# A change to a kernel

A Trainium2 kernel in Tile for eight cores. Each change is traced through the code before it is run; then its result is given, and at the end why.

## The inputs

From the reference program:

~~~python
D_MODEL = 1024
BATCH = 1
SEQ = 2048
DEPTH = 1
D_SSM = D_MODEL
SSM_HEAD_DIM = 64
SSM_HEADS = D_SSM // SSM_HEAD_DIM
SSM_GROUPS = 2
SSM_STATE = 128
CONV_WIDTH = 5
CHUNK = 128
D_XBC = D_SSM + 2 * SSM_GROUPS * SSM_STATE
ATTN_HEAD_DIM = 64
ATTN_HEADS = D_MODEL // ATTN_HEAD_DIM
ATTN_KV_HEADS = 4
D_ATTN = ATTN_HEADS * ATTN_HEAD_DIM
D_KV = ATTN_KV_HEADS * ATTN_HEAD_DIM
WINDOW = 128
BLOCK = 128
D_MIX = D_SSM + D_ATTN
D_FF = 4 * D_MODEL
EPS = 1e-6
IN_SIZES = (D_SSM, D_XBC, 2 * SSM_HEADS, D_ATTN, D_KV, D_KV)
D_IN = sum(IN_SIZES)
IN_OFFSETS = tuple(int(o) for o in np.cumsum(IN_SIZES)[:-1])
kernel_name = "hybrid_ssd_swa_encoder_layer"
_drawn_inputs = setup_float32
def setup_float32(seed: int = 0) -> dict:
    key = jax.random.key(0)
    ks = jax.random.split(key, 18)
    f32 = jnp.float32
    nrm = lambda k, shape, scale: jax.random.normal(k, shape, f32) * scale
    gain = lambda k, shape: 1.0 + 0.05 * jax.random.normal(k, shape, f32)
    dt0 = jnp.exp(jax.random.uniform(ks[5], (DEPTH, 2, SSM_HEADS), f32,
                                     jnp.log(1e-3), jnp.log(1e-1)))
    dt_bias = dt0 + jnp.log(-jnp.expm1(-dt0))
    a_log = jnp.log(jax.random.uniform(ks[6], (DEPTH, 2, SSM_HEADS), f32, 1.0, 16.0))
    return {
        "x": nrm(ks[0], (BATCH, SEQ, D_MODEL), 1.0),
        "norm_mix_pre": gain(ks[1], (DEPTH, D_MODEL)),
        "w_in": nrm(ks[2], (DEPTH, D_MODEL, D_IN), D_MODEL ** -0.5),
        "conv_w": nrm(ks[3], (DEPTH, CONV_WIDTH, D_XBC), CONV_WIDTH ** -0.5),
        "conv_b": nrm(ks[4], (DEPTH, D_XBC), 0.01),
        "dt_bias": dt_bias,
        "a_log": a_log,
        "d_skip": gain(ks[7], (DEPTH, SSM_HEADS)),
        "ssm_norm": gain(ks[8], (DEPTH, D_SSM)),
        "attn_sink": nrm(ks[9], (DEPTH, ATTN_HEADS), 0.5),
        "w_out": nrm(ks[10], (DEPTH, D_MIX, D_MODEL), D_MIX ** -0.5),
        "norm_mix_post": gain(ks[11], (DEPTH, D_MODEL)),
        "norm_mlp_pre": gain(ks[12], (DEPTH, D_MODEL)),
        "w_up": nrm(ks[13], (DEPTH, D_MODEL, D_FF), D_MODEL ** -0.5),
        "w_down": nrm(ks[14], (DEPTH, D_FF, D_MODEL), D_FF ** -0.5),
        "norm_mlp_post": gain(ks[15], (DEPTH, D_MODEL)),
    }
def setup_float32(seed=0):
    import zlib
    import numpy as np
    out = dict(_drawn_inputs(seed))
    spreads = {}
    factors = {'conv_b': 4.877, 'd_skip': 3.48, 'attn_sink': 8.0}
    for name, (base, spread) in spreads.items():
        noise = np.random.default_rng([zlib.crc32(name.encode()), seed]).standard_normal(out[name].shape)
        drawn = base * np.exp(spread * noise) if base else spread * noise
        out[name] = __import__('jax').numpy.asarray(drawn.astype(out[name].dtype))
    for name, factor in factors.items():
        out[name] = (out[name] * factor).astype(out[name].dtype)
    return out
def setup_inputs():
    return {k: jnp.asarray(v).astype(jnp.bfloat16) for k, v in setup_float32(0).items()}
~~~

## The kernel

This version passes the check below. Parts that the changes do not touch are left out, as marked.

~~~python
import numpy as np
import ml_dtypes
import concourse.bass as bass
import concourse.tile as tile
from concourse import mybir
from concourse.libnrt import PhysicalAddress, get_dma_mask_from_physical, logical_to_physical_core_id
AF = mybir.ActivationFunctionType
OP = mybir.AluOpType
BF = mybir.dt.bfloat16
FH = mybir.dt.float16
F32 = mybir.dt.float32
EPS = 1e-6
D = 1024
NH = 16
def input_shard_spec():
    return {}
def _consts():
    i = np.arange(128)
    le = (i[:, None] <= i[None, :]).astype(np.float64)
    ge = (i[:, None] >= i[None, :]).astype(np.float64)
    lt = (i[:, None] < i[None, :]).astype(np.float64)
    gt = (i[:, None] > i[None, :]).astype(np.float64)
# ... lines 23 to 41 left out
class Plan:
    def __init__(self, engines, slots):
        self.free = dict(engines)
        self.slots = {k: [[0.0] * n, 0] for k, n in slots.items()}
        self.steps = []
    def add(self, name, eng, dur, deps, fn, acq=(), rel=(), pri=50, at=0.0):
        self.steps.append(dict(name=name, eng=eng if isinstance(eng, tuple) else (eng,), dur=dur, deps=deps, fn=fn,
                               acq=acq, rel=rel, pri=pri, at=at))
        return name
    def run(self):
        end, held = {}, {}
        known = {st_["name"] for st_ in self.steps}
        left = sorted(self.steps, key=lambda st_: st_["pri"])
        order = []
        while left:
            best = None
            for st_ in left:
                if any(d not in end for d in st_["deps"]):
                    assert all(d in known for d in st_["deps"]), st_["deps"]
                    continue
                slot_t, ok = 0.0, True
                for tag, key in st_["acq"]:
                    ring, n = self.slots[tag]
                    v = ring[n % len(ring)]
                    if v is None:
                        ok = False
                        break
                    slot_t = max(slot_t, v + 0.1)
                if not ok:
                    continue
                for k, e in enumerate(st_["eng"]):
                    dep_t = max([st_["at"]] + [end[d][0] + (0.2 if end[d][1] != e else 0.06) for d in st_["deps"]])
                    dur = st_["dur"][k] if isinstance(st_["dur"], tuple) else st_["dur"]
                    start = max(self.free[e], dep_t, slot_t)
                    key = (round(start / 0.15), st_["pri"], start + dur)
                    if best is None or key < best[0]:
                        best = (key, start, dur, e, st_)
            assert best is not None, [st_["name"] for st_ in left]
            _, start, dur, e, st_ = best
            left.remove(st_)
            self.free[e] = start + dur
            end[st_["name"]] = (start + dur, e)
            for tag, key in st_["acq"]:
                ring, n = self.slots[tag]
                ring[n % len(ring)] = None
                held[key] = (tag, n % len(ring))
                self.slots[tag][1] = n + 1
            for key in st_["rel"]:
                tag, n = held.pop(key)
                self.slots[tag][0][n] = start + dur
            order.append((start, len(order), e, st_))
        for start, _, e, st_ in order:
            st_["fn"](e)
        return order
def kernel(tc, ins, outs):
    nc = tc.nc
    V, S, G, T = nc.vector, nc.scalar, nc.gpsimd, nc.tensor
# ... lines 99 to 105 left out
    wp = st.enter_context(tc.tile_pool(name="w", bufs=6))
    cp = st.enter_context(tc.tile_pool(name="const", bufs=1))
    ps = st.enter_context(tc.psum_pool(name="ps", bufs=8))
    NB = {"pj": 2, "s": 2, "pt": 2, "sd": 2}
    def psum(tag, shape, dt=F32, name="ps"):
        return ps.tile(shape, dt, name=name, tag=tag, bufs=NB[tag])
    def flat(ap):
        return ap.rearrange("p a b -> p (a b)")
    p_small = st.enter_context(tc.tile_pool(name="small", bufs=4))
    p1c = ExitStack()
    p1 = p1c.enter_context(tc.tile_pool(name="p1", bufs=1))
    p1r = p1c.enter_context(tc.tile_pool(name="p1r", bufs=2))
    wi, wo, wu, wd = ins["w_in"][0], ins["w_out"][0], ins["w_up"][0], ins["w_down"][0]
    def w_load(src, n, name, after=None):
        k = src.shape[0] // 128
        t = wp.tile([128, k, n], BF, name=name, tag="w")
        dm = nc.sync.dma_start(out=t[:], in_=src.rearrange("(c p) n -> p c n", p=128))
        if after is not None:
            tc.add_manual_dep(dm.ins, after.ins.name, mybir.DependencyInfo(mybir.DependencyClass.Sync, mybir.DependencyReason.DATA),
                              reason="weights behind the state exchange")
        return t
    hT = p1.tile([128, 8, 512], BF, name="hT")
    pid = nc.sync.partition_id()
    x = ins["x"]
    def k2tile(shape, name, dt=BF):
        return p1.tile(shape, dt, name=name, tag="k2", bufs=9)
    xt = [k2tile([128, D], f"x{j}") for j in range(4)]
    offs = [(pid * 256 + 1920) % 2048, pid * 256, pid * 256 + 128, (pid * 256 + 256) % 2048]
    vec = cp.tile([84, 128], BF, name="vec")
    nc.scalar.dma_start(out=vec[0:8, :], in_=ins["norm_mix_pre"][0].rearrange("(c p) -> c p", p=128))
    cb = cp.tile([128, 128], BF, name="cb")
# ... lines 137 to 140 left out
    flag = cp.tile([128, 20], F32, name="flag")
# ... lines 142 to 145 left out
    w_dt = cp.tile([128, 8, 32], BF, name="w_dt")
# ... lines 147 to 152 left out
    def bc_load(name, ap, n, dt=BF):
        t = cp.tile([128, n], dt, name=name)
        nc.sync.dma_start(out=t[:], in_=ap.partition_broadcast(128))
        return t
    dtb = bc_load("dtb", ins["dt_bias"][0].rearrange("a h -> (a h)"), 32)
    alg = bc_load("alg", ins["a_log"][0].rearrange("a h -> (a h)"), 32)
    ch = cp.tile([128, 640], FH, name="ch")
    nc.sync.dma_start(out=ch[:], in_=ch_d[:, :])
    gt_h, lt_h, le_h, ge_h, ones_h = (ch[:, 128 * i:128 * i + 128] for i in range(5))
    cbr = cp.tile([12, 128], BF, name="cbr")
    nc.sync.dma_start(out=cbr[:], in_=ins["conv_b"][0].rearrange("(c p) -> c p", p=128))
    dskb = cp.tile([128, 8], BF, name="dskb")
# ... lines 165 to 168 left out
    dist = cp.tile([128, 2, 384], BF, name="dist")
# ... lines 170 to 176 left out
    vecT = cp.tile([128, 84], F32, name="vecT")
    V.tensor_copy(vecT[:], vps[:])
    nmix, nssm, nmlp = vecT[:, 0:8], vecT[:, 68:76], vecT[:, 76:84]
    cwh = cp.tile([128, 60], F32, name="cwh")
    V.tensor_scalar(cwh[:], vecT[:, 8:68], 0.5, None, op0=OP.mult)
    def rstd_of(ss, name, scale=1.0 / D, eps=EPS, n=1):
        v = p_small.tile([128, n], F32, name=name + "v", tag="rs_v")
        V.tensor_scalar(v[:], ss, scale, eps, op0=OP.mult, op1=OP.add)
        r = p_small.tile([128, n], F32, name=name + "r", tag="rs_r")
        G.tensor_tensor(r[:], v[:], nhalf[:, 0:n], op=OP.pow)
        return r
    hts = [k2tile([128, D], f"h{j}") for j in range(4)]
    for pair in ((1, 2), (0, 3)):
        for j in pair:
            ss = p_small.tile([128, 1], F32, name=f"ss{j}", tag="ss")
            junk = p1r.tile([128, D], BF, name=f"junk{j}", tag="r2", bufs=3)
            if j in (1, 0):
                S.activation(junk[:], xt[j][:], AF.Square, accum_out=ss[:])
            else:
                V.scalar_tensor_tensor(junk[:], xt[j][:], 1.0, xt[j][:], op0=OP.mult, op1=OP.mult, accum_out=ss[:])
            r = rstd_of(ss[:], f"rx{j}")
            if j in (0, 3):
# ... lines 199 to 219 left out
    qT = p1.tile([128, 8, 256], BF, name="qT")
    def q_proj(i):
        pp = psum("pj", [128, 256], F32, f"qps{i}")
        for c in range(8):
            T.matmul(pp[:], w_q[i // 4][:, c, 128 * (i % 4):128 * (i % 4) + 128], hT[:, c, 128:384], start=c == 0, stop=c == 7)
        S.activation(qT[:, i, :], pp[:], AF.Copy, scale=flag[:, 4 + i:5 + i])
    for i in range(4):
        q_proj(i)
    u = p1.tile([128, 2, 32], F32, name="u")
    V.tensor_tensor(u[:], dps[:], dtb[:].unsqueeze(1).to_broadcast([128, 2, 32]), op=OP.add)
    au = p1.tile([128, 2, 32], F32, name="au")
# ... lines 231 to 233 left out
    dt = p1.tile([128, 2, 32], F32, name="dt")
    V.scalar_tensor_tensor(dt[:], u[:], 0.0, au[:], op0=OP.max, op1=OP.add)
    aexp = p1.tile([128, 32], F32, name="aexp")
    S.activation(aexp[:], alg[:], AF.Exp)
    dA0 = p1.tile([128, 2, 32], F32, name="dA0")
    V.scalar_tensor_tensor(dA0[:], dt[:], -1.0, aexp[:].unsqueeze(1).to_broadcast([128, 2, 32]), op0=OP.mult, op1=OP.mult)
    dA = p1.tile([128, 2, 32], FH, name="dA")
    V.tensor_scalar(dA[:], dA0[:], -60000.0, None, op0=OP.max)
    dAf = p1.tile([128, 2, 32], F32, name="dAf")
    V.tensor_copy(dAf[:], dA[:])
    nsnk = p1.tile([128, NH], F32, name="nsnk")
    V.tensor_scalar(nsnk[:], snk[:], -1.0, None, op0=OP.mult)
    dec = p1.tile([128, 2, 96], F32, name="dec")
# ... lines 247 to 254 left out
    wfb = p1.tile([128, 2, 32], F32, name="wfb")
    V.tensor_tensor(wfb[:], dec[:, :, 32:64], dt[:], op=OP.mult)
    mixT = cp.tile([128, 16, 256], BF, name="mixT")
    bcn = p1.tile([128, 4, 256], BF, name="bcn")
    xs = p1.tile([128, 8, 256], BF, name="xs")
    kT = p1.tile([128, 4, 512], BF, name="kT")
    vt = p1.tile([128, 4, 4, 65], BF, name="vt")
# ... lines 262 to 278 left out
    class Att:
        def __init__(self, c, g):
            self.c, self.g = c, g
            self.sp, self.sb, self.tp = {}, {}, {}
        def score(self, j):
            c, g, h = self.c, self.g, 4 * self.g + j
            if j == 0:
                self.nm = p1r.tile([128, 4], F32, name=f"nm{c}{g}", tag="nm")
                self.P = p1r.tile([128, 4, 384], BF, name=f"P{c}{g}", tag="P", bufs=2)
            hs = slice(64 * (h % 2), 64 * (h % 2) + 64)
            self.sp[j] = psum("s", [128, 384], F32, f"sp{c}{h}")
            T.matmul(self.sp[j][:], qT[hs, h // 2, 128 * c:128 * c + 128], kT[hs, g, 128 * c:128 * c + 384], start=True, stop=True)
        def prob(self, j):
            c, g, h = self.c, self.g, 4 * self.g + j
            slope = 2.0 ** (-8.0 * (h + 1) / NH)
            sb = p1r.tile([128, 384], F32, name=f"sb{c}{h}", tag="sb", bufs=2)
            V.tensor_tensor_reduce(sb[:], self.sp[j][:], dist[:, c, :], -slope, nsnk[:, h:h + 1], OP.add, OP.min, self.nm[:, j:j + 1])
            self.sb[j] = sb
        def expo(self, j):
            S.activation(self.P[:, j, :], self.sb[j][:], AF.Exp, bias=self.nm[:, j:j + 1], scale=-1.0)
        def sink_a(self):
            c, g = self.c, self.g
            self.es = p1r.tile([128, 4], F32, name=f"es{c}{g}", tag="es")
            V.tensor_tensor(self.es[:], self.nm[:], snk[:, 4 * g:4 * g + 4], op=OP.add)
        def sink_e(self):
            S.activation(self.es[:], self.es[:], AF.Exp)
        def turn_t(self, jj):
            c, g = self.c, self.g
            if jj == 0:
                self.PT = p1r.tile([128, 4, 3, 128], BF, name=f"PT{c}{g}", tag="PT", bufs=2)
            tp_ = psum("pt", [128, 2, 3, 128], BF, f"ptp{c}{g}{jj}")
            for j in range(2):
                for kb in range(3):
                    T.transpose(tp_[:, j, kb, :], self.P[:, 2 * jj + j, 128 * kb:128 * kb + 128], ident)
            self.tp[jj] = tp_
        def turn_c(self, jj, eng):
            tp_ = self.tp[jj]
            o, i_ = self.PT[:, 2 * jj:2 * jj + 2].rearrange("p a b c -> p (a b c)"), tp_[:].rearrange("p a b c -> p (a b c)")
            if eng is V:
                V.tensor_copy(o, i_)
            else:
                S.copy(o, i_)
        def av_t(self):
            c, g = self.c, self.g
            op_ = psum("pt", [128, 4, 65], F32, f"op{c}{g}")
            for j in range(4):
                for kb in range(3):
                    T.matmul(op_[:, j, :], self.PT[:, j, kb, :], vt[:, c + kb, g, :], start=kb == 0, stop=kb == 2)
            self.op = op_
        def av_v(self):
            c, g, op_ = self.c, self.g, self.op
            den = p1r.tile([128, 4], F32, name=f"den{c}{g}", tag="den")
            V.tensor_tensor(den[:], self.es[:], op_[:, :, 64], op=OP.add)
            V.reciprocal(den[:], den[:])
            self.ya = p1r.tile([128, 256], BF, name=f"ya{c}{g}", tag="ya")
            V.tensor_tensor(self.ya[:].rearrange("p (j d) -> p j d", j=4), op_[:, :, 0:64],
                            den[:].unsqueeze(2).to_broadcast([128, 4, 64]), op=OP.mult)
        def store_t(self):
            c, g = self.c, self.g
            yp = psum("pt", [128, 2, 128], BF, f"yap{c}{g}")
            for ct in range(2):
                T.transpose(yp[:, ct, :], self.ya[:, 128 * ct:128 * ct + 128], ident)
            self.yap = yp
        def store_c(self):
            c, g = self.c, self.g
            S.copy(mixT[:, 8 + 2 * g:10 + 2 * g, 128 * c:128 * c + 128], self.yap[:])
    def attention(c, gs):
        for g in gs:
            at = Att(c, g)
            for j in range(4):
                at.score(j)
                at.prob(j)
                at.expo(j)
            at.sink_a()
            at.sink_e()
            for jj in range(2):
                at.turn_t(jj)
                at.turn_c(jj, V if jj == 0 and g % 2 == 0 else S)
            at.av_t()
            at.av_v()
            at.store_t()
            at.store_c()
    diags = {}
    def diag_of(ct):
        dg = p1.tile([128, 5, 128], BF, name=f"diag{ct}", tag="diag", bufs=4)
        for tp in range(5):
            sc = cwh[:, tp * 12 + ct:tp * 12 + ct + 1]
            if tp == 4:
                S.activation(dg[:, tp, :], ident, AF.Copy, scale=sc)
            elif tp % 2 == 1:
                V.tensor_scalar(dg[:, tp, :], ident, sc, None, op0=OP.mult)
            else:
                G.tensor_scalar(dg[:, tp, :], ident, sc, 1.0, op0=OP.mult, op1=OP.mult)
        return dg
    def xbc(ct):
        if ct >= 8:
            w, o = w_bc, (ct - 8) * 128
        else:
            w, o = w_xs[ct // 4], (ct % 4) * 128
        dg = diag_of(ct)
        pp = psum("pj", [128, 260], F32, f"xbc{ct}")
        for c in range(8):
            T.matmul(pp[:], w[:, c, o:o + 128], hT[:, c, 126:386], start=c == 0, stop=c == 7)
        xb = p1r.tile([128, 260], BF, name=f"xb{ct}", tag="xb", bufs=3)
        if ct % 2 == 0:
            V.tensor_copy(xb[:], pp[:])
        else:
            S.copy(xb[:], pp[:])
        cps = psum("sd", [128, 256], F32, f"cps{ct}")
        for tp in range(5):
            T.matmul(cps[:], dg[:, tp, :], xb[:, tp:tp + 256], start=tp == 0, stop=False)
        T.matmul(cps[:], cbr[:], ident[0:12, ct:ct + 1].to_broadcast([12, 256]), start=False, stop=True)
        th = p1r.tile([128, 256], BF, name=f"th{ct}", tag="th", bufs=2)
        S.activation(th[:], cps[:], AF.Tanh)
        dst = bcn[:, ct - 8, :] if ct >= 8 else xs[:, ct, :]
        V.scalar_tensor_tensor(dst, th[:], 1.0, cps[:], op0=OP.add, op1=OP.mult)
    L = p1.tile([128, 2, 16, 128], BF, name="L")
    def decay_mats(c):
        for h0 in range(0, 16, 4):
            rf = p1r.tile([128, 4, 128], FH, name=f"rf{c}{h0}", tag="rf", bufs=2)
            rb = p1r.tile([128, 4, 128], FH, name=f"rb{c}{h0}", tag="rb", bufs=2)
# ... lines 400 to 411 left out
    dskf = p1.tile([128, 8], F32, name="dskf")
    V.tensor_copy(dskf[:], dskb[:])
    snd = p1.tile([128, 8, 264], BF, name="snd", tag="snd")
    s0 = p1.tile([128, 2, 1024], BF, name="s0")
    sndv = snd[:, :, 0:256].rearrange("p r (d f) -> p r d f", d=2)
    CBm, Bt = [], []
# ... lines 418 to 421 left out
    for c in range(2):
# ... lines 423 to 426 left out
        bt = p1.tile([128, 256], BF, name=f"bt{c}")
# ... lines 428 to 432 left out
        cbm = p1.tile([128, 2, 2, 128], BF, name=f"cbm{c}")
# ... lines 434 to 436 left out
    X = [k2tile([128, NH, 64], f"X{c}") for c in range(2)]
    XW = [[k2tile([128, NH, 64], f"xw{d}{c}") for d in range(2)] for c in range(2)]
    XF = [[k2tile([128, NH, 64], f"x{d}{c}") for d in range(2)] for c in range(2)]
    def xmul(eng, out, c, g, coef):
        hh = slice(8 * g, 8 * g + 8)
        eng.tensor_tensor(out[:, hh, :], X[c][:, hh, :], coef[:, hh].unsqueeze(2).to_broadcast([128, 8, 64]), op=OP.mult)
    ydiag, Ms, yz, sq, off_mm = {}, {}, {}, {}, {}
    def decay_mul(c, g, eng):
        for q in range(2):
            h0 = 8 * g + 4 * q
            Mf = p1r.tile([128, 4, 128], BF, name=f"Mf{c}{h0}", tag="Mf", bufs=2)
            Mb = p1r.tile([128, 4, 128], BF, name=f"Mb{c}{h0}", tag="Mb", bufs=2)
            for d, M in ((0, Mf), (1, Mb)):
                mi = eng.tensor_tensor(M[:], L[:, c, h0:h0 + 4, :], CBm[c][:, d, g, :].unsqueeze(1).to_broadcast([128, 4, 128]), op=OP.mult)
                if eng is G and c:
                    tc.add_manual_dep(mi.ins, off_mm[0, 0, 0, "s"].ins.name,
                                      mybir.DependencyInfo(mybir.DependencyClass.NoSync, mybir.DependencyReason.DATA),
                                      reason="behind the state exchange")
            Ms[c, g, q] = (Mf, Mb)
    for g in range(2):
        if g == 1:
            decay_mul(0, 0, G)
# ... lines 459 to 474 left out
        for d in range(2):
# ... lines 476 to 481 left out
            tm = p1r.tile([128, 8, 64], F32, name=f"stm{d}{g}", tag="pt", bufs=1)
            V.tensor_tensor(tm[:], fa[:],
                            dec[:, second, 64 + 16 * d + 8 * g:64 + 16 * d + 8 * g + 8].unsqueeze(2).to_broadcast([128, 8, 64]),
                            op=OP.mult)
            V.tensor_tensor(sndv[:, 4 * g:4 * g + 4, d, :], tm[:].rearrange("p (r a) b -> p r (a b)", a=2),
                            fb[:].rearrange("p (r a) b -> p r (a b)", a=2), op=OP.add)
    dprod = p1.tile([128, 2, 16], F32, name="dprod")
# ... lines 489 to 497 left out
    dskd = p1.tile([128, 8, 128], BF, name="dskd")
    for ct in range(8):
        S.activation(dskd[:, ct, :], ident, AF.Copy, scale=dskf[:, ct:ct + 1])
    rcv = p1.tile([128, 8, 264], BF, name="rcv")
# ... lines 502 to 506 left out
    ret = p1.tile([128, 8, 2, 2, 64], BF, name="ret", tag="snd")
    rv = rcv[:, :, 0:256].rearrange("p r (d a f) -> p r d a f", d=2, a=2)
    rdt = p1.tile([128, 8, 4], F32, name="rdt")
    rd = rdt[:].rearrange("p r (d a) -> p r d a", d=2)
    rcv2 = p1.tile([128, 8, 256], BF, name="rcv2")
    pv = rcv2[:].rearrange("p r (d f) -> p r d f", d=2)
    def scan():
        G.memset(ret[:, 0, 0], 0.0)
        G.memset(ret[:, 7, 1], 0.0)
        V.tensor_tensor(rdt[:], rcv[:, :, 256:260], rcv[:, :, 260:264], op=OP.add)
        for i in range(7):
            for d in range(2):
                r, to = (i, i + 1) if d == 0 else (7 - i, 6 - i)
                if i == 0:
                    V.tensor_copy(ret[:, to, d], rv[:, r, d])
                else:
                    for a in range(2):
                        V.scalar_tensor_tensor(ret[:, to, d, a], ret[:, r, d, a], rd[:, r, d, a:a + 1], rv[:, r, d, a],
                                               op0=OP.mult, op1=OP.add)
    def exchange_back():
        with tc.collective(replica_groups=grp, shared_outs=[rcv2[:]], sems=1) as cc:
            (sem,) = cc.sems
            cc.remote_dma_broadcast_einops(rcv2[:], ret[:].rearrange("p r d a f -> p r (d a f)"), remote_sem=sem,
                                           rearrange="R p S f -> S p R f")
            cc.wait_inc(sem, 16, acquire=[rcv2[:]])
    eoff = p1.tile([128, 2, 32], F32, name="eoff")
    for d in range(2):
        first, second = (0, 1) if d == 0 else (1, 0)
        dd = slice(16 * d, 16 * d + 16)
        V.tensor_copy(eoff[:, first, dd], dec[:, first, dd])
        V.tensor_tensor(eoff[:, second, dd], dec[:, second, dd], dec[:, first, 64 + 16 * d:80 + 16 * d], op=OP.mult)
    zg = [p1.tile([128, D], BF, name=f"zg{t}") for t in range(2)]
    zp = {}
    def gate_mm(t, i, q):
        if q == 0:
            zp[t, i] = psum("pj", [128, 512], F32, f"zps{t}{i}")
        for c in (2 * q, 2 * q + 1):
            T.matmul(zp[t, i][:], hT[:, c, 128 + 128 * t:256 + 128 * t], w_z[i][:, c, :], start=c == 0, stop=c == 7)
    def gate_tanh(t, i):
        zp[t, i, "th"] = th = p1r.tile([128, 512], BF, name=f"zth{t}{i}", tag="yc", bufs=2)
        S.activation(th[:], zp[t, i][:], AF.Tanh, scale=0.5)
    def gate_mul(t, i):
        V.scalar_tensor_tensor(zg[t][:, 512 * i:512 * i + 512], zp[t, i, "th"][:], 1.0, zp[t, i][:], op0=OP.add, op1=OP.mult)
    def state_mm(c, g, d, state, tag="s"):
        op_ = psum(tag, [128, 8, 64], F32, f"yo{c}{g}{d}")
        op_mm = T.matmul(flat(op_[:]), bcn[:, 2 + g, 128 * c:128 * c + 128], state, start=True, stop=True)
        off_mm[c, g, d, tag] = op_mm
        return op_
    def state_scale(c, g, d, op_, decay):
        t = p1r.tile([128, 8, 64], BF, name=f"yt{c}{g}{d}", tag=f"yt{d}", bufs=2 - d)
        V.tensor_tensor(t[:], op_[:], decay[:, c, 16 * d + 8 * g:16 * d + 8 * g + 8].unsqueeze(2).to_broadcast([128, 8, 64]), op=OP.mult)
        return t
    def state_acc(c, g, t, last):
        T.matmul(flat(ydiag[c, g][:]), ident, flat(t[:]), start=False, stop=last)
    def ssd_diag(c, g, q):
        sl = slice(128 * c, 128 * c + 128)
        if q == 0:
            ydiag[c, g] = psum("sd", [128, 8, 64], F32, f"yp{c}{g}")
        yp = ydiag[c, g]
        Mf, Mb = Ms[c, g, q]
        for j in range(4):
            h = 8 * g + 4 * q + j
            if j % 2 == 0:
                T.matmul(flat(yp[:, 4 * q + j:4 * q + j + 2, :]), xs[:, h // 2, sl], dskd[:, h // 2, :], start=(q == 0 and j == 0), stop=False)
            T.matmul(yp[:, 4 * q + j, :], Mf[:, j, :], XF[c][0][:, h, :], start=False, stop=False)
            T.matmul(yp[:, 4 * q + j, :], Mb[:, j, :], XF[c][1][:, h, :], start=False, stop=False)
    def local_mm(c, g, tag):
        d = 0 if c == 1 else 1
        return state_mm(c, g, d, s0[:, d, 512 * g:512 * g + 512], tag)
    def gated_v(c, g):
        if g == 0:
            sq[c] = p_small.tile([128, 2], F32, name=f"yss2{c}", tag="ss2")
            yz[c] = p1r.tile([128, NH, 64], BF, name=f"yz{c}", tag="r2", bufs=3)
        hh = slice(8 * g, 8 * g + 8)
        V.tensor_tensor(yz[c][:, hh, :], ydiag[c, g][:], zg[c][:].rearrange("p (h d) -> p h d", d=64)[:, hh, :], op=OP.mult)
    def gated_s(c, g):
        hh = slice(8 * g, 8 * g + 8)
        junk = p1r.tile([128, 512], BF, name=f"yjunk{c}{g}", tag="yc", bufs=2)
        S.activation(junk[:], flat(yz[c][:, hh, :]), AF.Square, accum_out=sq[c][:, g:g + 1])
    def ssd_rstd(c):
        ss = p_small.tile([128, 1], F32, name=f"yss{c}", tag="ss")
        V.tensor_tensor(ss[:], sq[c][:, 0:1], sq[c][:, 1:2], op=OP.add)
        return rstd_of(ss[:], f"ry{c}", scale=1.0 / D, eps=4 * EPS)
    yns, ysps = {}, {}
    def ssd_yn(c, r):
        yns[c] = p1r.tile([128, D], BF, name=f"yn{c}", tag="r2", bufs=3)
        V.tensor_scalar(yns[c][:], flat(yz[c][:]), r[:], None, op0=OP.mult)
    def ssd_ysp(c, tag):
        ysps[c] = psum(tag, [128, 8, 128], BF, f"ysp{c}")
        for ct in range(8):
            T.transpose(ysps[c][:, ct, :], yns[c][:, 128 * ct:128 * ct + 128], ident)
    def ssd_mix(c, k):
        cs = slice(4 * k, 4 * k + 4)
        V.tensor_tensor(mixT[:, cs, 128 * c:128 * c + 128], ysps[c][:, cs], nssm[:, cs].unsqueeze(2).to_broadcast([128, 4, 128]), op=OP.mult)
    x1 = [cp.tile([128, D], F32, name=f"x1_{t}") for t in range(2)]
    h2T = cp.tile([128, 8, 256], BF, name="h2T")
    def post_a(t, halves, wb, nm):
        ss2 = p_small.tile([128, 2], F32, name=f"{nm}ss{t}", tag="ss2")
        pws = []
        for i in range(2):
            jk = cp.tile([128, 512], BF, name=f"{nm}jk{t}{i}", tag="h2")
            S.activation(jk[:], halves[i][:], AF.Square, accum_out=ss2[:, i:i + 1])
            pw = cp.tile([128, 512], F32, name=f"{nm}pw{t}{i}", tag="pw", bufs=2)
            V.tensor_tensor(pw[:], halves[i][:], wb[:, 512 * i:512 * i + 512], op=OP.mult)
            pws.append(pw)
        ss = p_small.tile([128, 1], F32, name=f"{nm}s{t}", tag="ss")
        V.tensor_tensor(ss[:], ss2[:, 0:1], ss2[:, 1:2], op=OP.add)
        return pws, rstd_of(ss[:], f"{nm}r{t}")
    def post_b(pr, resid, out_t):
        pws, r = pr
        for i in range(2):
            s = slice(512 * i, 512 * i + 512)
            V.scalar_tensor_tensor(out_t[:, s], pws[i][:], r[:], resid[:, s], op0=OP.mult, op1=OP.add)
    def post(t, halves, wb, resid, out_t, nm):
        post_b(post_a(t, halves, wb, nm), resid, out_t)
    mx = {}
    def mix_part(t, n, i):
        if t not in mx:
            mx[t] = [psum("pj", [128, 512], F32, f"mx{t}{i_}") for i_ in range(2)]
        T.matmul(mx[t][i][:], mixT[:, (n + 8) % 16, 128 * t:128 * t + 128], w_o[n // 4][:, n % 4, 512 * i:512 * i + 512], start=n == 0, stop=n == 15)
    pst = {}
    def post_sq(t, i):
        if i == 0:
            pst[t, "ss2"] = p_small.tile([128, 2], F32, name=f"mxss{t}", tag="ss2")
        jk = cp.tile([128, 512], BF, name=f"mxjk{t}{i}", tag="h2")
        S.activation(jk[:], mx[t][i][:], AF.Square, accum_out=pst[t, "ss2"][:, i:i + 1])
    def post_pw(t, i):
        pst[t, i] = cp.tile([128, 512], F32, name=f"mxpw{t}{i}", tag="pw", bufs=2)
        V.tensor_tensor(pst[t, i][:], mx[t][i][:], wpost[:, 512 * i:512 * i + 512], op=OP.mult)
    def post_r(t):
        ss = p_small.tile([128, 1], F32, name=f"mxs{t}", tag="ss")
        V.tensor_tensor(ss[:], pst[t, "ss2"][:, 0:1], pst[t, "ss2"][:, 1:2], op=OP.add)
        pst[t, "r"] = rstd_of(ss[:], f"mxr{t}")
    def post_x(t):
        for i in range(2):
            s = slice(512 * i, 512 * i + 512)
            V.scalar_tensor_tensor(x1[t][:, s], pst[t, i][:], pst[t, "r"][:], xres[1 + t][:, s], op0=OP.mult, op1=OP.add)
    def h2_sq(t):
        ss2 = p_small.tile([128, 2], F32, name=f"h2ss{t}", tag="ss2")
        for i in range(2):
            jk = cp.tile([128, 512], BF, name=f"h2jk{t}{i}", tag="h2")
            S.activation(jk[:], x1[t][:, 512 * i:512 * i + 512], AF.Square, accum_out=ss2[:, i:i + 1])
        return ss2
    def h2_rstd(t, ss2):
        ss = p_small.tile([128, 1], F32, name=f"h2s{t}", tag="ss")
        V.tensor_tensor(ss[:], ss2[:, 0:1], ss2[:, 1:2], op=OP.add)
        return rstd_of(ss[:], f"h2r{t}")
    def h2_mul(t, r):
        h2 = cp.tile([128, D], BF, name=f"h2_{t}", tag="h2")
        V.tensor_scalar(h2[:], x1[t][:], r[:], None, op0=OP.mult)
        return h2
    def h2_turn(t, i, h2):
        hp = psum("pt", [128, 4, 128], BF, f"h2p{t}{i}")
        for ct in range(4):
            T.transpose(hp[:, ct, :], h2[:, 512 * i + 128 * ct:512 * i + 128 * ct + 128], ident)
        return hp
    def h2_copy(t, i, hp, e):
        tk = slice(128 * t, 128 * t + 128)
        cs = slice(4 * i, 4 * i + 4)
        if e == "V":
            V.tensor_tensor(h2T[:, cs, tk], hp[:], nmlp[:, cs].unsqueeze(2).to_broadcast([128, 4, 128]), op=OP.mult)
        else:
            for ct in range(4):
                S.activation(h2T[:, 4 * i + ct, tk], hp[:, ct, :], AF.Copy, scale=nmlp[:, 4 * i + ct:4 * i + ct + 1])
    wpost = k2tile([128, D], "wpost")
    late = [nc.sync.dma_start(out=wpost[:], in_=ins["norm_mix_post"][0].partition_broadcast(128))]
    xres = [None, k2tile([128, D], "xr1"), k2tile([128, D], "xr2")]
    for j in (1, 2):
        late.append(nc.sync.dma_start(out=xres[j][:], in_=x[0, bass.ds(offs[j], 128), :]))
    ET = mybir.EngineType
    ENG = {"V": V, "S": S, "G": G, "T": T}
    pl = Plan({"T": 86.0, "V": 88.0, "S": 88.0, "G": 90.5},
              {"pj": 2, "s": 2, "pt": 2, "sd": 2, "sb": 2, "P": 2, "PT": 2, "yt0": 2, "yt1": 1, "yc": 2, "M": 2, "h2": 1, "pw": 2,
               "nm": 2, "es": 2, "den": 2, "ya": 2})
    box = {}
    def keep(key, fn):
        def go(e):
            box[key] = fn(e)
        return go
    at = [Att(1, g) for g in range(4)]
# ... lines 687 to 704 left out
    for t in range(2):
        for i in range(2):
            p = 20 if t == 0 else 27
            prev = []
            for q in range(4):
                prev = [pl.add(f"zm{t}{i}{q}", "T", 0.53, prev + ([f"zm{(2 * t + i - 1) // 2}{(i + 1) % 2}0"] if q == 0 and (t or i) else []),
                               lambda e, t=t, i=i, q=q: gate_mm(t, i, q), acq=[("pj", f"zps{t}{i}")] if q == 0 else [], pri=p)]
            pl.add(f"zt{t}{i}", "S", 0.48, prev, lambda e, t=t, i=i: gate_tanh(t, i), acq=[("yc", f"zth{t}{i}")], pri=p)
            pl.add(f"zz{t}{i}", "V", 0.6, [f"zt{t}{i}"], lambda e, t=t, i=i: gate_mul(t, i), rel=[f"zps{t}{i}", f"zth{t}{i}"], pri=p - 15 if t == 0 else p)
    pl.add("scan", "V", 5.0, ["zz00"], lambda e: scan(), pri=1, at=93.4)
    pl.add("back", "G", 0.3, ["scan", "M01"], lambda e: exchange_back(), pri=1)
    pl.add("here", "G", 2.2, ["back"], lambda e: None, pri=1)
    first = {}
    for c in range(2):
        for g in range(2):
            p = 22 + g if c == 0 else 41 + g
            if (c, g) != (0, 0):
                pre = {(0, 1): ["dg001"], (1, 0): ["om000", "dg011"], (1, 1): ["M10", "dg101"]}[c, g]
                pl.add(f"M{c}{g}", "G", 4.5, pre, lambda e, c=c, g=g: decay_mul(c, g, G), pri=p)
            for q in range(2):
                pl.add(f"dg{c}{g}{q}", "T", 0.4, ([f"M{c}{g}"] if (c, g) != (0, 0) else []) + ([f"dg{c}{g}0"] if q else []) + ([f"dg{c}00"] if g and not q else []),
                       lambda e, c=c, g=g, q=q: ssd_diag(c, g, q), acq=[("sd", f"yp{c}{g}")] if q == 0 else [], pri=p, at=90.2 if c == 0 else 0.0)
            d = 0 if c == 1 else 1
            pl.add(f"lm{c}{g}", "T", 0.26, [f"dg{c}{g}1"], keep(f"lm{c}{g}", lambda e, c=c, g=g: local_mm(c, g, "s")), acq=[("s", f"lo{c}{g}")], pri=p)
            pl.add(f"ls{c}{g}", "V", 0.6, [f"lm{c}{g}"], keep(f"ls{c}{g}", lambda e, c=c, g=g, d=d: state_scale(c, g, d, box[f"lm{c}{g}"], dec)),
                   acq=[(f"yt{d}", f"lt{c}{g}")], rel=[f"lo{c}{g}"], pri=p)
            pl.add(f"la{c}{g}", "T", 0.26, [f"ls{c}{g}"], lambda e, c=c, g=g: state_acc(c, g, box[f"ls{c}{g}"], False), rel=[f"lt{c}{g}"], pri=p)
            p = 2 if c == 0 else 43
# ... lines 733 to 749 left out
    for t in range(2):
# ... lines 751 to 769 left out
        for i in range(2):
            pl.add(f"ht{t}{i}", "T", 0.26, [f"ho{t}"], keep(f"ht{t}{i}", lambda e, t=t, i=i: h2_turn(t, i, box[f"ho{t}"])),
                   acq=[("pt", f"hq{t}{i}")], rel=[f"h2{t}"] if i else [], pri=p)
            pl.add(f"hc{t}{i}", ("V", "S"), (0.6, 1.0), [f"ht{t}{i}"], lambda e, t=t, i=i: h2_copy(t, i, box[f"ht{t}{i}"], e), rel=[f"hq{t}{i}"], pri=p)
    with tc.manual_schedule(engines={ET.PE, ET.DVE, ET.Activation}):
        pl.run()
    for dm in late:
        tc.add_manual_dep(dm.ins, off_mm[0, 0, 1, "s"].ins.name, mybir.DependencyInfo(mybir.DependencyClass.Sync, mybir.DependencyReason.DATA),
                          reason="loads behind the state exchange")
    p1c.close()
    p2 = st.enter_context(tc.tile_pool(name="p2", bufs=1, reuse_waits="tile"))
    fT = p2.tile([128, 32, 256], BF, name="fT")
    w_u = [w_load(wu[:, 512 * i:512 * i + 512], 512, f"w_u{i}", off_mm[0, 0, 1, "s"] if i == 0 else None) for i in range(8)]
    w_d = []
    for i in range(8):
        t = p2.tile([128, 4, D], BF, name=f"w_d{i}")
        nc.sync.dma_start(out=t[:], in_=wd[512 * i:512 * i + 512, :].rearrange("(c p) n -> p c n", p=128))
        w_d.append(t)
    wmlp = p2.tile([128, D], BF, name="wmlp")
    nc.sync.dma_start(out=wmlp[:], in_=ins["norm_mlp_post"][0].partition_broadcast(128))
    def up(f, tk, n):
        pp = psum(("sd", "s")[f % 2], [128, 2, n], F32, f"up{f}_{tk.start}")
        for a in range(2):
            ff = 2 * f + a
            for c in range(8):
                T.matmul(pp[:, a, :], w_u[ff // 4][:, c, 128 * (ff % 4):128 * (ff % 4) + 128], h2T[:, c, tk], start=c == 0, stop=c == 7)
        rl = p2.tile([128, 2, n], F32, name=f"rl{f}_{tk.start}", tag="rl", bufs=3)
        S.activation(rl[:], pp[:], AF.Relu)
        V.tensor_tensor(fT[:, 2 * f:2 * f + 2, tk], rl[:], pp[:], op=OP.mult)
    NS = 8
    for tk in (slice(0, 128), slice(128, 256)):
        for f in range(NS):
            up(f, tk, 128)
    for f in range(NS, 16):
        up(f, slice(0, 256), 256)
    dst = outs[0][0].rearrange("(r t p) f -> t p r f", r=8, t=2)
    every = [p2.tile([128, 7, D], BF, name=f"every{t}") for t in range(2)]
# ... lines 807 to 812 left out
            def phys(r):
                return logical_to_physical_core_id(arm.logical - rank + r, arm.node_id_4)
# ... lines 815 to 825 left out
    with tc.collective(replica_groups=grp, shared_outs=[every[0][:], every[1][:]], sems=4) as cc:
        for t in range(2):
            tk = slice(128 * t, 128 * t + 128)
            halves = []
            for i in range(2):
                pp = psum("pj" if t == 0 else "pt", [128, 512], F32, f"dn{t}{i}")
                for k in range(32):
                    T.matmul(pp[:], fT[:, k, tk], w_d[k // 4][:, k % 4, 512 * i:512 * i + 512], start=k == 0, stop=k == 31)
                halves.append(pp)
            yo = p2.tile([128, D], BF, name=f"yo{t}", tag="yo")
            post(t, halves, wmlp, x1[t], yo, "dn")
# ... lines 837 to 843 left out
~~~

## The check

Each version is built for the chip and then run in the instruction-level simulator with its race detector on. The run must end, and the outputs must be finite and agree with the reference within bounds. A version can fail by a data race, a semaphore race, a deadlock, NaN or inf, wrong values, a read of memory that it has not written, or a refusal by the build. The simulator fills memory that was never written with NaN and refuses most reads of bytes that still belong to an earlier tile. Tile gives a tile its slot at its first write; tiles of one tag take their slots in the order in which the code first writes them, while other ready work may be reordered; a deadlock over slots is found when the kernel is built. The race detector takes semaphore waits and drains, with what follows from them, as order. Queue order serves between TensorE's matmuls and transposes, except in the row-tile case below; on another engine it does not order a compute instruction's write after an earlier compute instruction's read, whatever the distance. It also counts as data races, when nothing orders them, two engines on one PSUM bank and 32-partition quadrant, reads included; two matmuls from different row tiles of one tiling mode into one bank and quadrant; and two Pool instructions in which different Q7 cores both read or both write the same 16 partitions, the cores being counted from each operand's start partition. A wait on an engine's compute instruction covers its earlier compute instructions. Most reads of SBUF or PSUM bytes last written under another tensor's name are refused, padding included.

## Change 1, to the kernel above

~~~diff
--- before.py
+++ after.py
@@ -116,13 +116,12 @@
     p1 = p1c.enter_context(tc.tile_pool(name="p1", bufs=1))
     p1r = p1c.enter_context(tc.tile_pool(name="p1r", bufs=2))
     wi, wo, wu, wd = ins["w_in"][0], ins["w_out"][0], ins["w_up"][0], ins["w_down"][0]
-    def w_load(src, n, name, after=None):
+    def w_load(src, n, name, late=None):
         k = src.shape[0] // 128
         t = wp.tile([128, k, n], BF, name=name, tag="w")
         dm = nc.sync.dma_start(out=t[:], in_=src.rearrange("(c p) n -> p c n", p=128))
-        if after is not None:
-            tc.add_manual_dep(dm.ins, after.ins.name, mybir.DependencyInfo(mybir.DependencyClass.Sync, mybir.DependencyReason.DATA),
-                              reason="weights behind the state exchange")
+        if late is not None:
+            late.append(dm)
         return t
     hT = p1.tile([128, 8, 512], BF, name="hT")
     pid = nc.sync.partition_id()
@@ -189,7 +188,7 @@
     for pair in ((1, 2), (0, 3)):
         for j in pair:
             ss = p_small.tile([128, 1], F32, name=f"ss{j}", tag="ss")
-            junk = p1r.tile([128, D], BF, name=f"junk{j}", tag="r2", bufs=3)
+            junk = p1r.tile([128, D], BF, name=f"junk{j}", tag="r2", bufs=2)
             if j in (1, 0):
                 S.activation(junk[:], xt[j][:], AF.Square, accum_out=ss[:])
             else:
@@ -441,21 +440,17 @@
         hh = slice(8 * g, 8 * g + 8)
         eng.tensor_tensor(out[:, hh, :], X[c][:, hh, :], coef[:, hh].unsqueeze(2).to_broadcast([128, 8, 64]), op=OP.mult)
     ydiag, Ms, yz, sq, off_mm = {}, {}, {}, {}, {}
-    def decay_mul(c, g, eng):
-        for q in range(2):
-            h0 = 8 * g + 4 * q
-            Mf = p1r.tile([128, 4, 128], BF, name=f"Mf{c}{h0}", tag="Mf", bufs=2)
-            Mb = p1r.tile([128, 4, 128], BF, name=f"Mb{c}{h0}", tag="Mb", bufs=2)
-            for d, M in ((0, Mf), (1, Mb)):
-                mi = eng.tensor_tensor(M[:], L[:, c, h0:h0 + 4, :], CBm[c][:, d, g, :].unsqueeze(1).to_broadcast([128, 4, 128]), op=OP.mult)
-                if eng is G and c:
-                    tc.add_manual_dep(mi.ins, off_mm[0, 0, 0, "s"].ins.name,
-                                      mybir.DependencyInfo(mybir.DependencyClass.NoSync, mybir.DependencyReason.DATA),
-                                      reason="behind the state exchange")
-            Ms[c, g, q] = (Mf, Mb)
+    def decay_mul(c, g, q, eng):
+        h0 = 8 * g + 4 * q
+        Mf = p1r.tile([128, 4, 128], BF, name=f"Mf{c}{h0}", tag="Mf", bufs=2)
+        Mb = p1r.tile([128, 4, 128], BF, name=f"Mb{c}{h0}", tag="Mb", bufs=2)
+        for d, M in ((0, Mf), (1, Mb)):
+            eng.tensor_tensor(M[:], L[:, c, h0:h0 + 4, :], CBm[c][:, d, g, :].unsqueeze(1).to_broadcast([128, 4, 128]), op=OP.mult)
+        Ms[c, g, q] = (Mf, Mb)
     for g in range(2):
         if g == 1:
-            decay_mul(0, 0, G)
+            for q in range(2):
+                decay_mul(0, 0, q, G)
         xbc(4 * g)
         xbc(4 * g + 1)
         attention(0, [2 * g])
@@ -483,7 +478,7 @@
             V.tensor_tensor(tm[:], fa[:],
                             dec[:, second, 64 + 16 * d + 8 * g:64 + 16 * d + 8 * g + 8].unsqueeze(2).to_broadcast([128, 8, 64]),
                             op=OP.mult)
-            V.tensor_tensor(sndv[:, 4 * g:4 * g + 4, d, :], tm[:].rearrange("p (r a) b -> p r (a b)", a=2),
+            snd_last = V.tensor_tensor(sndv[:, 4 * g:4 * g + 4, d, :], tm[:].rearrange("p (r a) b -> p r (a b)", a=2),
                             fb[:].rearrange("p (r a) b -> p r (a b)", a=2), op=OP.add)
     dprod = p1.tile([128, 2, 16], F32, name="dprod")
     V.tensor_tensor(flat(dprod[:]), dec[:, 0, 64:96], dec[:, 1, 64:96], op=OP.mult)
@@ -535,7 +530,7 @@
         dd = slice(16 * d, 16 * d + 16)
         V.tensor_copy(eoff[:, first, dd], dec[:, first, dd])
         V.tensor_tensor(eoff[:, second, dd], dec[:, second, dd], dec[:, first, 64 + 16 * d:80 + 16 * d], op=OP.mult)
-    zg = [p1.tile([128, D], BF, name=f"zg{t}") for t in range(2)]
+    zg = [k2tile([128, D], f"zg{t}") for t in range(2)]
     zp = {}
     def gate_mm(t, i, q):
         if q == 0:
@@ -576,7 +571,7 @@
     def gated_v(c, g):
         if g == 0:
             sq[c] = p_small.tile([128, 2], F32, name=f"yss2{c}", tag="ss2")
-            yz[c] = p1r.tile([128, NH, 64], BF, name=f"yz{c}", tag="r2", bufs=3)
+            yz[c] = p1r.tile([128, NH, 64], BF, name=f"yz{c}", tag="r2", bufs=2)
         hh = slice(8 * g, 8 * g + 8)
         V.tensor_tensor(yz[c][:, hh, :], ydiag[c, g][:], zg[c][:].rearrange("p (h d) -> p h d", d=64)[:, hh, :], op=OP.mult)
     def gated_s(c, g):
@@ -589,7 +584,7 @@
         return rstd_of(ss[:], f"ry{c}", scale=1.0 / D, eps=4 * EPS)
     yns, ysps = {}, {}
     def ssd_yn(c, r):
-        yns[c] = p1r.tile([128, D], BF, name=f"yn{c}", tag="r2", bufs=3)
+        yns[c] = p1r.tile([128, D], BF, name=f"yn{c}", tag="r2", bufs=2)
         V.tensor_scalar(yns[c][:], flat(yz[c][:]), r[:], None, op0=OP.mult)
     def ssd_ysp(c, tag):
         ysps[c] = psum(tag, [128, 8, 128], BF, f"ysp{c}")
@@ -600,6 +595,8 @@
         V.tensor_tensor(mixT[:, cs, 128 * c:128 * c + 128], ysps[c][:, cs], nssm[:, cs].unsqueeze(2).to_broadcast([128, 4, 128]), op=OP.mult)
     x1 = [cp.tile([128, D], F32, name=f"x1_{t}") for t in range(2)]
     h2T = cp.tile([128, 8, 256], BF, name="h2T")
+    NS = 8
+    fE = cp.tile([128, 2 * NS, 128], BF, name="fE")
     def post_a(t, halves, wb, nm):
         ss2 = p_small.tile([128, 2], F32, name=f"{nm}ss{t}", tag="ss2")
         pws = []
@@ -677,7 +674,7 @@
     ENG = {"V": V, "S": S, "G": G, "T": T}
     pl = Plan({"T": 86.0, "V": 88.0, "S": 88.0, "G": 90.5},
               {"pj": 2, "s": 2, "pt": 2, "sd": 2, "sb": 2, "P": 2, "PT": 2, "yt0": 2, "yt1": 1, "yc": 2, "M": 2, "h2": 1, "pw": 2,
-               "nm": 2, "es": 2, "den": 2, "ya": 2})
+               "rle": 2, "nm": 2, "es": 2, "den": 2, "ya": 2})
     box = {}
     def keep(key, fn):
         def go(e):
@@ -712,18 +709,21 @@
             pl.add(f"zt{t}{i}", "S", 0.48, prev, lambda e, t=t, i=i: gate_tanh(t, i), acq=[("yc", f"zth{t}{i}")], pri=p)
             pl.add(f"zz{t}{i}", "V", 0.6, [f"zt{t}{i}"], lambda e, t=t, i=i: gate_mul(t, i), rel=[f"zps{t}{i}", f"zth{t}{i}"], pri=p - 15 if t == 0 else p)
     pl.add("scan", "V", 5.0, ["zz00"], lambda e: scan(), pri=1, at=93.4)
-    pl.add("back", "G", 0.3, ["scan", "M01"], lambda e: exchange_back(), pri=1)
+    pl.add("back", "G", 0.3, ["scan", "M011"], lambda e: exchange_back(), pri=1)
     pl.add("here", "G", 2.2, ["back"], lambda e: None, pri=1)
-    first = {}
+    for q in range(2):
+        pl.add(f"M00{q}", "G", 0.0, [], lambda e: None, acq=[("M", f"Mt00{q}")], pri=0, at=-100.0)
     for c in range(2):
         for g in range(2):
             p = 22 + g if c == 0 else 41 + g
             if (c, g) != (0, 0):
-                pre = {(0, 1): ["dg001"], (1, 0): ["om000", "dg011"], (1, 1): ["M10", "dg101"]}[c, g]
-                pl.add(f"M{c}{g}", "G", 4.5, pre, lambda e, c=c, g=g: decay_mul(c, g, G), pri=p)
+                pre = {(0, 1): ["dg000"], (1, 0): ["back", "dg010"], (1, 1): ["rp0", "dg100"]}[c, g]
+                for q in range(2):
+                    pl.add(f"M{c}{g}{q}", ("V", "G"), (0.68, 2.22), pre + ([f"M{c}{g}0"] if q else []), lambda e, c=c, g=g, q=q: decay_mul(c, g, q, ENG[e]),
+                           acq=[("M", f"Mt{c}{g}{q}")], pri=p)
             for q in range(2):
-                pl.add(f"dg{c}{g}{q}", "T", 0.4, ([f"M{c}{g}"] if (c, g) != (0, 0) else []) + ([f"dg{c}{g}0"] if q else []) + ([f"dg{c}00"] if g and not q else []),
-                       lambda e, c=c, g=g, q=q: ssd_diag(c, g, q), acq=[("sd", f"yp{c}{g}")] if q == 0 else [], pri=p, at=90.2 if c == 0 else 0.0)
+                pl.add(f"dg{c}{g}{q}", "T", 0.4, ([f"M{c}{g}{q}"] if (c, g) != (0, 0) else []) + ([f"dg{c}{g}0"] if q else []) + ([f"dg{c}00"] if g and not q else []),
+                       lambda e, c=c, g=g, q=q: ssd_diag(c, g, q), acq=[("sd", f"yp{c}{g}")] if q == 0 else [], rel=[f"Mt{c}{g}{q}"], pri=p, at=90.2 if c == 0 else 0.0)
             d = 0 if c == 1 else 1
             pl.add(f"lm{c}{g}", "T", 0.26, [f"dg{c}{g}1"], keep(f"lm{c}{g}", lambda e, c=c, g=g: local_mm(c, g, "s")), acq=[("s", f"lo{c}{g}")], pri=p)
             pl.add(f"ls{c}{g}", "V", 0.6, [f"lm{c}{g}"], keep(f"ls{c}{g}", lambda e, c=c, g=g, d=d: state_scale(c, g, d, box[f"lm{c}{g}"], dec)),
@@ -771,7 +771,28 @@
             pl.add(f"ht{t}{i}", "T", 0.26, [f"ho{t}"], keep(f"ht{t}{i}", lambda e, t=t, i=i: h2_turn(t, i, box[f"ho{t}"])),
                    acq=[("pt", f"hq{t}{i}")], rel=[f"h2{t}"] if i else [], pri=p)
             pl.add(f"hc{t}{i}", ("V", "S"), (0.6, 1.0), [f"ht{t}{i}"], lambda e, t=t, i=i: h2_copy(t, i, box[f"ht{t}{i}"], e), rel=[f"hq{t}{i}"], pri=p)
-    with tc.manual_schedule(engines={ET.PE, ET.DVE, ET.Activation}):
+    upp = {}
+    def up_mm(f, q):
+        if q == 0:
+            upp[f] = psum(("sd", "s")[f % 2], [128, 2, 128], F32, f"up{f}_0")
+        a, ff = q // 2, 2 * f + q // 2
+        for c in range(4 * (q % 2), 4 * (q % 2) + 4):
+            T.matmul(upp[f][:, a, :], w_u[ff // 4][:, c, 128 * (ff % 4):128 * (ff % 4) + 128], h2T[:, c, 0:128], start=c == 0, stop=c == 7)
+    def up_relu(f):
+        upp[f, "r"] = cp.tile([128, 2, 128], F32, name=f"rle{f}", tag="rle", bufs=2)
+        S.activation(upp[f, "r"][:], upp[f][:], AF.Relu)
+    def up_sq(f):
+        V.tensor_tensor(fE[:, 2 * f:2 * f + 2, :], upp[f, "r"][:], upp[f][:], op=OP.mult)
+    w_u = [w_load(wu[:, 512 * i:512 * i + 512], 512, f"w_u{i}", late if i == 0 else None) for i in range(4)]
+    for f in range(NS):
+        prev = ["hc00", "hc01", f"gz1{1 - f % 2}" if f < 2 else f"uq{f - 2}"]
+        prev.append("om111" if f % 2 else "gz11")
+        for q in range(4):
+            prev = [pl.add(f"up{f}{q}", "T", 0.265, prev, lambda e, f=f, q=q: up_mm(f, q), acq=[(("sd", "s")[f % 2], f"upp{f}")] if q == 0 else [],
+                           pri=70 + f, at=0.0 if f < 4 else (135.0 if f < 6 else 138.5))]
+        pl.add(f"ur{f}", "S", 0.26, prev, lambda e, f=f: up_relu(f), acq=[("rle", f"rl{f}")], pri=70 + f)
+        pl.add(f"uq{f}", "V", 0.34, [f"ur{f}"], lambda e, f=f: up_sq(f), rel=[f"upp{f}", f"rl{f}"], pri=70 + f)
+    with tc.manual_schedule(engines={ET.PE, ET.DVE, ET.Activation, ET.Pool}):
         pl.run()
     for dm in late:
         tc.add_manual_dep(dm.ins, off_mm[0, 0, 1, "s"].ins.name, mybir.DependencyInfo(mybir.DependencyClass.Sync, mybir.DependencyReason.DATA),
@@ -779,7 +800,7 @@
     p1c.close()
     p2 = st.enter_context(tc.tile_pool(name="p2", bufs=1, reuse_waits="tile"))
     fT = p2.tile([128, 32, 256], BF, name="fT")
-    w_u = [w_load(wu[:, 512 * i:512 * i + 512], 512, f"w_u{i}", off_mm[0, 0, 1, "s"] if i == 0 else None) for i in range(8)]
+    w_u += [w_load(wu[:, 512 * i:512 * i + 512], 512, f"w_u{i}") for i in range(4, 8)]
     w_d = []
     for i in range(8):
         t = p2.tile([128, 4, D], BF, name=f"w_d{i}")
@@ -796,10 +817,8 @@
         rl = p2.tile([128, 2, n], F32, name=f"rl{f}_{tk.start}", tag="rl", bufs=3)
         S.activation(rl[:], pp[:], AF.Relu)
         V.tensor_tensor(fT[:, 2 * f:2 * f + 2, tk], rl[:], pp[:], op=OP.mult)
-    NS = 8
-    for tk in (slice(0, 128), slice(128, 256)):
-        for f in range(NS):
-            up(f, tk, 128)
+    for f in range(NS):
+        up(f, slice(128, 256), 128)
     for f in range(NS, 16):
         up(f, slice(0, 256), 256)
     dst = outs[0][0].rearrange("(r t p) f -> t p r f", r=8, t=2)
@@ -830,7 +849,7 @@
             for i in range(2):
                 pp = psum("pj" if t == 0 else "pt", [128, 512], F32, f"dn{t}{i}")
                 for k in range(32):
-                    T.matmul(pp[:], fT[:, k, tk], w_d[k // 4][:, k % 4, 512 * i:512 * i + 512], start=k == 0, stop=k == 31)
+                    T.matmul(pp[:], fE[:, k, :] if t == 0 and k < 2 * NS else fT[:, k, tk], w_d[k // 4][:, k % 4, 512 * i:512 * i + 512], start=k == 0, stop=k == 31)
                 halves.append(pp)
             yo = p2.tile([128, D], BF, name=f"yo{t}", tag="yo")
             post(t, halves, wmlp, x1[t], yo, "dn")
~~~

### Trace

1. Hunks in order.
- `w_load`: the `after` dependency becomes `late.append(dm)`. Tag `w`, 6 slots.
- `junk`, `yz`, `yn`: tag `r2` goes from 3 slots to 2.
- `decay_mul`: split per `q`, with the NoSync dependency gone. Tags `Mf` and `Mb`, 2 slots each.
- `snd_last`: a name only.
- `zg`: two tiles move from their own places in `p1` to tag `k2`, 9 slots.
- `fE` [128,16,128] BF and `rle` (2 slots of [128,2,128] F32) are added to `cp`.
- Plan: ring `rle`; steps `M{c}{g}{q}` on V or G; ring `M` now acquired; `back` waits on `M011`.
- `up_mm`, `up_relu`, `up_sq` join the plan and use PSUM `sd`/`s`. `w_u[0..3]` loads move ahead of `pl.run()`. Pool joins the manual schedule.
- After the plan: `w_u` 4 to 7; `up` for tokens 128:256 only when f < 8; the down matmul reads `fE` for t = 0, k < 16.

2. SBUF space. In the plan phase, `fE` adds 4096 bytes and `rle` 2048. `zg` gives back 4096 and `r2` 2048, so the sum does not change. In the `p2` phase `cp` is 6144 bytes larger.
- Printed `cp` tiles: small constants 4896, `mixT` 8192, `x1` 8192, `h2T` 4096, `fE` 4096, `rle` 2048, `h2` 2048, `pw` 4096, total 37664.
- `w`: 6 × 8192 = 49152.
- `p2`: `fT` 16384, `w_d` 65536, `wmlp` 2048, `every` 28672, `rl` 6144, `yo` 2048, total 120832.
- Together 207648 against about 212992, 5344 under the limit before the small pool and unseen tiles. No overflow follows from printed lines.

3. Values of the early MLP. `up_mm(f, q)` gives a = 0,0,1,1 and c = 0..3, 4..7, with `start=c == 0`, `stop=c == 7`. The a = 1 group's start comes after the a = 0 group has ended, so clearing the bank's bits costs nothing, which fits the Trainium skill's PSUM page on `first_mm`. f = 0 writes `fE[:, 0:2]`, f = 4 writes 8:10, f = 7 writes 14:16. The reader takes `fE[:, k, :]` for k = 0..15 when t = 0, and `fT[:, k, tk]` otherwise. `fT[:, 0:16, 128:256]` is written by the shortened loop, and 16:32 in full. Every byte read has a writer under its name.

4. Operand legality. `up_sq` has one PSUM input and one SBUF input and writes SBUF. G's `decay_mul` touches only SBUF. Both are legal.

5. `r2` with two slots. Does `yn` find a slot beside `yz`? `yz0` and `yn0` fill two; `yz1` needs `yz0` gone, which follows from `ssd_yn(0)`. `yn1` needs `yn0` gone, after `ssd_ysp(0)`. The plan lines that order these are left out, so no failure can be shown here.

6. `M` ring. `M00q` takes both slots with dummies at -100, while the real tiles were written by `decay_mul(0, 0, q, G)` before the plan. `M010` needs `Mt000`, released by `dg000`; `M011` needs `dg001`. `dg{c}{g}{q}` needs `M{c}{g}{q}`. The chain moves forward.

7. `w` tag. `w_u0` now stands in the code before the plan that reads `w_z` and `w_o`. With six slots, the predecessors are presumably `w_z0`, `w_z1`, `w_o0..3`, so `w_u2` needs `w_o0` read for both token blocks. `mix_part` takes n = 0..7 from the attention half, which can run early, and the `at` of 135 and 138.5 holds f ≥ 4 back. The mix steps are left out; no cycle is shown.

8. `k2` order. The code's first writes are x0..3, h0..3, X (2), XW (4), XF (4), then `wpost` by `nc.sync.dma_start(out=wpost[:]...`, then `xr1`, `xr2`. Only then does `pl.run()` emit `gate_mul`, which writes `zg[t]`. By count, 4 XF + `wpost` + 2 `xr` + 2 `zg` = 9, so capacity fits. What does the order demand? Tiles of one tag are first written in code order, so `zg0` must come after the DMAs of `wpost`, `xr1` and `xr2`.

9. When may those DMAs run? `late` holds all three, and after the plan each gets a Sync dependency on `off_mm[0, 0, 1, "s"]`. That key is set by `state_mm` from `local_mm(0, 0, "s")`, where d = 1 for c = 0: step `lm00`. So `zz00` (first write of `zg0`) waits for `wpost`'s slot turn, and that waits for `lm00`. Before the change `zg` had places of its own and no such link.

10. Does `lm00` depend on `zz00` in turn? PE and DVE orders are fixed by the plan. By hand, ignoring the left-out attention steps: zm000 86.00–86.53, zm001 to 87.12, zm010 to 87.65, zm002 to 88.18, zm011 to 88.71, zm003 to 89.24. Then zt00 runs 89.44–89.92 and zz00 90.12–90.72. On T, zm012 and zm013 end at 90.36, dg000 at 90.76, and dg001 runs 90.82–91.22. At 91.22 zm100 has key round(91.22/0.15) = 608, while `lm00`, ready at 91.28, has 609. zm100 goes first. It needs `pj`, and both slots are held by zps00 and zps01; zps00 is released by `zz00`.

11. The circle: T stops at zm100 for `zz00`; `zz00` waits for `wpost` to be first written; `wpost` waits for `lm00`; `lm00` stands behind zm100 on T. The attention steps may shift these times. They also offer a second closing: `lm00` takes one of two `s` slots, which chunk-1 scores also use and which V's `prob` releases. Any such `prob` placed after `zz00` on V closes the same circle if `lm00` cannot get its slot without that release. For the version to escape, everything ahead of `lm00` on T must be free of V work after `zz00`, although `zz00` has priority 5 and is planned before `lm00`.

12. Pool in the manual schedule. Trace order holds for Pool, and ordinary data dependencies point backwards in it, so this adds no circle by itself. The removed dependency on M10 is replaced by `pre` "back". Only the `late` edges point forwards.

13. Weighing. Values, operands and capacity close. The fault met first is the slot order in `k2`: `zg` behind loads that wait for a matmul which the plan places after work needing `zg`'s writer. That is a circular wait found at build. It rests on unseen attention steps only for exact times. The forecast is a deadlock.

Verdict before the run: it deadlocks (chance of passing: 30 in 100).

### Result

The version deadlocked.

~~~text
concourse.bass_interp.DeadlockException: Deadlock detected!
Tile zps10_1388 (needed by I-1389, InstMatmult from kernel.py::539) is waiting for a slot of tag 'pj' of pool 'ps' (bufs=2); all of that tag's slots are held by zps00_1331, zps01_1336.
If the tiles on a line above must be live at the same time, raise bufs= for their tag or give some of them another tag.
Core 0, ins I-1316, InstDMACopy from kernel.py::669 deadlocked waiting for instruction I-1515, InstMatmult from kernel.py::547 to complete in instruction I-1316
Core 0, ins I-1319, InstDMACopy from kernel.py::672 deadlocked waiting for instruction I-1515, InstMatmult from kernel.py::547 to complete in instruction I-1319
Core 0, ins I-1319, InstDMACopy from kernel.py::672 deadlocked waiting for instruction I-1316, InstDMACopy from kernel.py::669 to start in instruction I-1319
Core 0, ins I-1320, InstDMACopy from kernel.py::672 deadlocked waiting for instruction I-1515, InstMatmult from kernel.py::547 to complete in instruction I-1320
Core 0, ins I-1320, InstDMACopy from kernel.py::672 deadlocked waiting for instruction I-1319, InstDMACopy from kernel.py::672 to start in instruction I-1320
Core 0, ins I-1322, InstDMACopy from kernel.py::122 deadlocked waiting for instruction I-1515, InstMatmult from kernel.py::547 to complete in instruction I-1322
Core 0, ins I-1324, InstDMACopy from kernel.py::122 deadlocked waiting for instruction I-1322, InstDMACopy from kernel.py::122 to start in instruction I-1324
Core 0, ins I-1326, InstDMACopy from kernel.py::122 deadlocked waiting for instruction I-1324, InstDMACopy from kernel.py::122 to start in instruction I-1326
Core 0, ins I-1355, InstTensorScalarPtr from kernel.py::544 deadlocked waiting for instruction I-1320, InstDMACopy f
~~~

## Trying a fix

Step 11 found it: zps10 (I-1389) lacks a pj slot, held by zps00; I-1355 waits on a load (cut, likely I-1320); the loads await I-1515. Pointing the `late` edges at `snd_last`, before the plan, frees `zg0` without giving back its k2 slots.

~~~diff
--- before.py
+++ after.py
@@ -796,5 +796,5 @@
         pl.run()
     for dm in late:
-        tc.add_manual_dep(dm.ins, off_mm[0, 0, 1, "s"].ins.name, mybir.DependencyInfo(mybir.DependencyClass.Sync, mybir.DependencyReason.DATA),
+        tc.add_manual_dep(dm.ins, snd_last.ins.name, mybir.DependencyInfo(mybir.DependencyClass.Sync, mybir.DependencyReason.DATA),
                           reason="loads behind the state exchange")
     p1c.close()
~~~

`snd_last` is traced before the plan, so the four `late` edges point backwards and `zz00` can follow the loads. The k2 count stays at nine. The first fault may hide another: `w_u2` and `w_u3` likely need `w_o` slots before the early MLP, and 207648 printed bytes leave little room in the last phase. The unseen steps keep both open, but the known circle is gone. Chance of passing: 77 in 100.

The patched version passed the check.

The run confirms that edges from `snd_last` end the circle, and that `k2`, `w` and the last phase fit; it was not run on a chip. The patch cures the fault and keeps all of change 1. It gives up the hold of four loads behind the state exchange, so their `reason` no longer fits. Issuing the `k2` loads inside the plan, after `zg`'s first writes, might be another place to mend. The forecast's `w_o` order was a guess at left-out lines.

## Why change 1 failed

Tiles of one tag take their slots in the order of their first writes in the code. That rule is given with the check and decides the case. Before the change `zg` had places of its own in `p1`, so loads traced ahead of the plan could wait for a matmul inside it without holding up `gate_mul`.

On a chip. The build stops while the instructions are being ordered, so no program exists and nothing reaches a chip.

The trace in hindsight. Steps 8 and 9 decided it, apart from the matmul that step 9 names: the `k2` order and the `late` edges. Step 11 rightly has `zm100` held on `pj` until `zz00` runs, ahead of the matmul that the loads wait for.

Step 9 names `lm00` for the key, and steps 10 and 11 build on that, but it is probably not the matmul waited for. The dependency is added after `pl.run()` and takes the last matmul stored under the key. Its reason reads "loads behind the state exchange", and I-1515 comes 126 instruction numbers after I-1389, so a left-out step behind the exchange likely sets the key again. Such a matmul would wait through `back` and `scan` for `zz00`, and the circle would close whatever the exact times.

Step 12 is false in "Only the `late` edges point forwards": the `w_u` loads, also traced before the plan, wait by step 7's own reckoning for `w` slots freed by plan matmuls, which are forward waits too.

Step 10's exact times rested on left-out attention steps, as step 11 said; the message settles that the matmul needing `zps10` stands ahead of I-1515. Steps 5 and 7 left `r2` and `w` open. The patched version keeps two `r2` slots and the `w_u` loads ahead of the plan, and it passed, so neither is a fault there.

To carry over. When a tile moves into a shared tag, list the tag's first writes in code order and check whether an earlier one waits, by a manual dependency or in any other way, for an instruction that is queued behind the moved tile's writer or depends on it.
